# A change to a kernel

A Trainium2 kernel in Tile. Each change is traced through the code before it is run; then its result is given, and at the end why.

## The inputs

From the reference program:

~~~python
D_MODEL = 1024
BATCH = 1
SEQ = 1024
DEPTH = 2
DEC_BATCH = 1
DEC_SEQ = 512
PAST_LEN = 128
N_EVEN = (DEPTH + 1) // 2
N_ODD = DEPTH // 2
BLOCK = 128
ROPE_THETA = 10000.0
EPS = 1e-6
HEAD_DIM = 64
CONV_CH = D_MODEL // 2
CONV_WIDTH = 31
SWA_HEADS = (D_MODEL // 2) // HEAD_DIM
SWA_KV_HEADS = 2
WINDOW = 128
DIFF_HEADS = (D_MODEL // 2) // (2 * HEAD_DIM)
DIFF_WIDTH = DIFF_HEADS * 2 * HEAD_DIM
SSM_INNER = D_MODEL // 2
SSM_HEAD_DIM = 64
SSM_HEADS = SSM_INNER // SSM_HEAD_DIM
SSM_GROUPS = 2
SSM_STATE = 128
SSM_CONV = 5
SSM_CHUNK = 128
SSM_CONV_DIM = SSM_INNER + 2 * SSM_GROUPS * SSM_STATE
EVEN_SPLITS = (2 * CONV_CH, CONV_CH, SWA_HEADS * HEAD_DIM, SWA_KV_HEADS * HEAD_DIM,
               SWA_KV_HEADS * HEAD_DIM, SWA_HEADS * HEAD_DIM)
ODD_SPLITS = (DIFF_WIDTH, DIFF_WIDTH, DIFF_WIDTH, DIFF_WIDTH,
              SSM_INNER, SSM_CONV_DIM, SSM_HEADS, SSM_HEADS)
IN_EVEN = sum(EVEN_SPLITS)
IN_ODD = sum(ODD_SPLITS)
F32 = jnp.float32
~~~

The reference program's inputs, by name, type and shape:

~~~text
x_prompt: float32 [1, 1024, 1024]
x_sample: float32 [1, 512, 1024]
norm_g: float32 [2, 1024]
w_in0: float32 [1, 1024, 2816]
conv_w: float32 [1, 31, 512]
conv_b: float32 [1, 512]
conv_ln_g: float32 [1, 512]
conv_ln_b: float32 [1, 512]
sink: float32 [1, 8]
w_out0: float32 [1, 1024, 1024]
w_in1: float32 [1, 1024, 3600]
lambda_q1: float32 [1, 64]
lambda_k1: float32 [1, 64]
lambda_q2: float32 [1, 64]
lambda_k2: float32 [1, 64]
diff_norm_g: float32 [1, 128]
ssm_conv_w: float32 [1, 5, 1024]
ssm_conv_b: float32 [1, 1024]
dt_bias_f: float32 [1, 8]
dt_bias_b: float32 [1, 8]
a_log_f: float32 [1, 8]
a_log_b: float32 [1, 8]
d_skip: float32 [1, 8]
ssm_norm_g: float32 [1, 512]
w_out1: float32 [1, 1024, 1024]
final_norm_g: float32 [1024]
~~~

## The kernel

This version passes the check below.

~~~python
import math
from contextlib import ExitStack, nullcontext
import numpy as np
import concourse.bass as bass
import concourse.tile as tile
from concourse import mybir
from concourse._compat import with_exitstack
F32 = mybir.dt.float32
F32R = mybir.dt.float32r
AF = mybir.ActivationFunctionType
ALU = mybir.AluOpType
AX = mybir.AxisListType
PSUM = bass.MemoryType.PSUM
DRAM = bass.MemoryType.DRAM
P = 128
DM = 1024
KT = DM // P
CH = 512
EPS = 1e-6
BIG = -1e30
LAM_INIT = 0.8 - 0.6 * math.exp(-0.3 * 1)
PC_G0, PC_G1, PC_GF, PC_CB, PC_LG, PC_LB = 0, 8, 16, 24, 28, 32
PC_CW = 36
PC_SB = PC_CW + 124
PC_SW = PC_SB + 8
PC_DG = PC_SW + 40
PC_SG = PC_DG + 1
PC_DTB = PC_SG + 4
PC_AL = PC_DTB + 1
NPRM = PC_AL + 1
RW_SINK, RW_DS, RW_LAM = 0, 8, 16
NROW = 16 + 256
PHASES = {
    "A1": (dict(cs=2, a=2, xs=1, fir=3, y6=5), dict(pjx=4, msx=1)),
    "A2": (dict(raw=2, k4=3, v2=1, ct=9, ss=1, v4=1, m2=3, pT=3, pr=8, q6=2), dict(pjx=1, s1=3, trx=1)),
    "B1a": (dict(ct=5, ss=1, m2=4, a=3, y6=2), dict(pjx=5)),
    "B1b": (dict(rk=2, lk=4, cs=2, p4=4, x3=2, bc=2, xd=2, y=2, t=1, nx=4, pb=1, yc=2, zt=1), dict(sg=1, msx=2, trx=1)),
    "B2": (dict(k4=4, v2=1, v4=1, q6=2, raw=2, pr=4, m2=2, pT=2, ss=1, ct=2), dict(s1=4, msx=1)),
    "O1": (dict(m2=4, ct=8, ss=1), dict(pjx=5)),
}
SHARED = dict(wr=3, e2=4, bcs=1)
BANKS = dict(pj=1, tr=1, ms=1)
@with_exitstack
def trunk_kernel(ctx, tc, x_p, x_s, xt_p, xt_s, w0, w1, wdt, wo0, wo1, prm_d, row_d, cos_d, sin_d, cst_d, dlt_d, y_p, y_s):
    nc = tc.nc
    V, S, G, T_ = nc.vector, nc.scalar, nc.gpsimd, nc.tensor
    dma = nc.sync.dma_start
    def pool(name, bufs, **kw):
        return ctx.enter_context(tc.tile_pool(name=name, bufs=bufs, **kw))
    cp = pool("cp", 1)
    wp = pool("wp", 3)
    tp = pool("tp", 2)
    xp = pool("xp", 6)
    dp = pool("dp", 1, space=DRAM)
    pp = pool("pp", 1, space=PSUM)
    cnt = [0]
    def nm(s):
        cnt[0] += 1
        return f"{s}_{cnt[0]}"
    ph = {}
    def phase(name):
        if "stack" in ph:
            ph["stack"].close()
        st = ExitStack()
        if name is not None:
            ph["sb"], ph["ps"] = PHASES[name]
            kw = {} if not ph.get("on") else {"reuse_waits": "tile"}
            ph["on"] = True
            ph["sbp"] = {t: st.enter_context(tc.tile_pool(name=f"s{name}_{t}", bufs=1, **kw)) for t in ph["sb"]}
            ph["psp"] = {t: st.enter_context(tc.tile_pool(name=f"p{name}_{t}", bufs=1, space=PSUM, **kw))
                         for t in ph["ps"]}
        ph["stack"] = st
    def sb(tag, shape, dt=F32):
        if tag in SHARED:
            return wp.tile(list(shape), dt, tag=tag, name=nm(tag), bufs=SHARED[tag])
        return ph["sbp"][tag].tile(list(shape), dt, tag=tag, name=nm(tag), bufs=ph["sb"][tag])
    def pm(tag, shape=(P, CH)):
        extra = ph["ps"].get(tag + "x", 0)
        if extra:
            n = ph[tag] = (ph.get(tag, -1) + 1) % (BANKS[tag] + extra)
            if n >= BANKS[tag]:
                tag += "x"
        if tag in BANKS:
            return pp.tile(list(shape), F32, tag=tag, name=nm(tag), bufs=BANKS[tag])
        return ph["psp"][tag].tile(list(shape), F32, tag=tag, name=nm(tag), bufs=ph["ps"][tag])
    def x16():
        return xp.tile([P, KT, CH], F32R, tag="x16", name=nm("x16"))
    def tiny(n, tag, bufs=3):
        return tp.tile([P, n], F32, tag=tag, name=nm(tag), bufs=bufs)
    def const(shape, name, src=None, dt=F32):
        t = cp.tile(list(shape), dt, tag=name, name=name)
        if src is not None:
            dma(out=t, in_=src)
        return t
    def dram(shape, name, dt=F32):
        return dp.tile(list(shape), dt, tag=name, name=name)
    PAIR = (P, 2, CH)
    QUAD = (P, 4, P)
    HEADS = (P, 8, 64)
    prm = const([P, NPRM], "prm")
    cst = const([P, 5, P], "cst")
    ident = cst[:, 0, :]
    m_le, m_gt, m_ge, m_lt = (cst[:, i, :] for i in (1, 2, 3, 4))
    ones = const([P, P], "ones")
    V.memset(ones, 1.0)
    mean_w = const([P, P], "mean_w")
    V.memset(mean_w, 1.0 / 512)
    mhalf = const([P, 12], "mhalf")
    V.memset(mhalf, -0.5)
    SQ = [(x_p, y_p, 0, 2), (x_s, y_s, 2, 1)]
    XT = [xt_p, xt_s]
    CHUNKS = [(0, 0), (0, 1), (1, 0)]
    def xin(g):
        s, c = CHUNKS[g]
        return SQ[s][0].rearrange("(k p) t -> p k t", p=P)[:, :, c * CH:(c + 1) * CH]
    def yout(g):
        s, c = CHUNKS[g]
        return SQ[s][1].rearrange("(k p) t -> p k t", p=P)[:, :, c * CH:(c + 1) * CH]
    def pos(g):
        c = CHUNKS[g][1]
        return slice(c * CH, (c + 1) * CH)
    def tok(g):
        return slice(g * CH, (g + 1) * CH)
    TT = 3 * CH
    NBT = TT // P
    R = NBT * 8
    x1d = dram([P, KT, TT], "x1d")
    x2d = dram([P, KT, TT], "x2d")
    catd = [dram([P, KT, TT], f"cat{i}d") for i in range(2)]
    qd = [dram([4, P, TT], f"q{i}d") for i in range(2)]
    kd = [dram([1 if i == 0 else 4, P, TT], f"k{i}d") for i in range(2)]
    vd = [dram([1 if i == 0 else 4, P, NBT, P], f"v{i}d") for i in range(2)]
    gd = [dram([P, 4, TT], f"g{i}d") for i in range(4)]
    xbd = dram([P, NBT, 768], "xbd")
    bcd = dram([P, 4, TT], "bcd")
    pvd = dram([P, NBT, CH], "pvd")
    acd = dram([2, 3, R, P], "acd")
    nld = dram([2, NBT * 2, 12, P], "nld")
    def rstd_of(ssq, n, scale, eps=None):
        v = tiny(12, "v")
        if eps is None:
            V.tensor_scalar(out=v[:, 0:n], in0=ssq, scalar1=scale, scalar2=EPS, op0=ALU.mult, op1=ALU.add)
        else:
            V.scalar_tensor_tensor(out=v[:, 0:n], in0=ssq, scalar=scale, in1=eps, op0=ALU.mult, op1=ALU.add)
        r = tiny(12, "r")
        G.tensor_tensor(out=r[:, 0:n], in0=v[:, 0:n], in1=mhalf[:, 0:n], op=ALU.pow)
        return r
    def tok_sum(slabs, n=4, tag="ms"):
        acc = pm(tag, (P, 12))[:, 0:n]
        for t in range(n):
            for i, sl in enumerate(slabs):
                T_.matmul(acc[:, t:t + 1], sl[:, t * P:(t + 1) * P], ones[:, 0:1],
                          start=(i == 0), stop=(i == len(slabs) - 1))
        return acc
    def tok_bcast(r, n=4, copy=True):
        bc = pm("ms", (P, n * P))
        for t in range(n):
            ph["last"] = T_.matmul(bc[:, t * P:(t + 1) * P], r[:, t:t + 1].to_broadcast([P, P]), ident,
                                   start=True, stop=True)
        if not copy:
            return bc
        o = sb("bcs", (P, n * P))
        S.activation(out=o, in_=bc, func=AF.Copy)
        return o
    def split_into(x, xh, xl, eng, g=None):
        if g is None:
            S.activation(out=xh, in_=x, func=AF.Copy)
            eng.tensor_tensor(out=xl, in0=x, in1=xh.bitcast(F32), op=ALU.subtract)
        else:
            S.activation(out=xh, in_=x, func=AF.Copy, scale=g)
            V.scalar_tensor_tensor(out=xl, in0=x, scalar=g, in1=xh.bitcast(F32), op0=ALU.mult, op1=ALU.subtract)
    def scaled(x, gcol, k, bc, n=2):
        for i in range(n):
            V.scalar_tensor_tensor(out=x[:, i, :], in0=x[:, i, :], scalar=prm[:, gcol + k + i:gcol + k + i + 1],
                                   in1=bc, op0=ALU.mult, op1=ALU.mult)
    def wide(tag="y6"):
        return sb(tag, (P, 3, CH)) if tag == "y6" else sb("a", (P, 3, CH + 30))[:, :, 0:CH]
    def tok_load(g):
        sq, c = CHUNKS[g]
        if g:
            slot = xp.tile([P, 4, DM], F32, tag="x16", name=nm("x16"))
        xt = []
        for t in range(4):
            if g:
                xt.append(slot[:, t, :])
            else:
                xt.append(sb("cs", (P, DM)) if t < 2 else
                          sb("a", (P, 3, CH + 30)).rearrange("p g t -> p (g t)")[:, 0:DM])
            dma(out=xt[t], in_=XT[sq][c * CH + t * P:c * CH + (t + 1) * P, :])
        return xt
    def tok_ssq(xt):
        ssq = tiny(12, "ssq")[:, 0:4]
        for t in range(4):
            S.activation(out=xt[t], in_=xt[t], func=AF.Square, accum_out=ssq[:, t:t + 1])
        return ssq
    def x_load(g, ks):
        x, n = [], 3
        for k in range(ks.start, ks.stop, n):
            m = min(n, ks.stop - k)
            t = wide()[:, 0:m, :]
            dma(out=t, in_=xin(g)[:, k:k + m, :])
            x += [(t, k, m)]
        return x
    def norm_first(x, ssq, copy=True):
        bc = tok_bcast(rstd_of(ssq, 4, 1.0 / DM), 4, copy)
        gate_ins.append(ph["last"])
        xh, xl = x16(), x16()
        for t, k, n in x:
            for i in range(n):
                scaled(t[:, i:i + 1, :], PC_G0, k + i, bc, 1)
                split_into(t[:, i, :], xh[:, k + i, :], xl[:, k + i, :], G if (k + i) // 3 == 1 else V)
        return xh, xl
    gate_ins = []
    HK = KT // 2
    def load_w(src, n=P, order=(0, 1), early=False):
        r = {}
        for i in order:
            if early:
                raw = sb("xs", (P, HK, P))
                wh, wl = (sb("fir", (P, HK, P), F32R) for _ in range(2))
            else:
                raw = sb("wr", (P, HK, P))[:, :, 0:n]
                wh, wl = (wp.tile([P, HK, P], F32R, tag=tg, name=nm(tg))[:, :, 0:n] for tg in ("wh", "wl"))
            dma(out=raw, in_=src[:, HK * i:HK * i + HK, :])
            S.activation(out=wh, in_=raw, func=AF.Copy)
            G.tensor_tensor(out=wl, in0=raw, in1=wh.bitcast(F32), op=ALU.subtract)
            r[i] = (wh, wl)
        return r
    def proj(w, x, m=P, ks=tuple(range(KT)), after=None, k0=0):
        xh, xl = x
        acc = pm("pj")[0:m, :]
        for k in ks:
            wh, wl = w[k // HK]
            kk = k % HK
            with nullcontext() if after is None or k < k0 else tc.issue_after(after.ins):
                T_.matmul(acc, wh[:, kk, :], xh[:, k, :], start=(k == ks[0]), stop=False)
                T_.matmul(acc, wh[:, kk, :], xl[:, k, :], start=False, stop=False)
                T_.matmul(acc, wl[:, kk, :], xh[:, k, :], start=False, stop=(k == ks[-1]))
        return acc
    phase("A1")
    s = [tok_ssq(tok_load(0))]
    dma(out=prm, in_=prm_d)
    x = [x_load(0, range(0, 3))]
    dma(out=cst, in_=cst_d[:, 0:5, :])
    wg = load_w(w0[1], order=(0,))
    x[0] += x_load(0, range(3, 8))
    wg.update(load_w(w0[1], order=(1,)))
    wv = load_w(w0[0], order=(0,))
    wv.update(load_w(w0[0], order=(1,), early=True))
    xt = [tok_load(1)]
    x += [x_load(1, range(8))]
    xt += [tok_load(2)]
    s += [tok_ssq(xt[0])]
    xn = [norm_first(x[0], s[0], False), norm_first(x[1], s[1])]
    s += [tok_ssq(xt[1])]
    xn += [norm_first(x_load(2, range(8)), s[2])]
    w_first = wg, wv
    rows = const([P, 16], "rows", row_d[0, 0:16].partition_broadcast(P))
    cs_ = {}
    def load_cs():
        for n, src in (("cos", cos_d), ("sin", sin_d)):
            cs_[n] = sb("cs", (P, 1024))
            dma(out=cs_[n], in_=src)
    cr = const([P, 3, P], "cr", dt=F32R)
    ngt = sb("fir", (P, 2, P))
    dma(out=ngt, in_=cst_d[:, 5:7, :])
    V.tensor_copy(out=cr[:, 0, :], in_=ident)
    V.tensor_copy(out=cr[:, 1:3, :], in_=ngt)
    ident_r, neg_lo, neg_hi = cr[:, 0, :], cr[:, 1, :], cr[:, 2, :]
    cwh = const([P, 4, 32], "cwh")
    V.memset(cwh, 0.0)
    V.tensor_scalar(out=cwh[:, :, 0:31], in0=prm[:, PC_CW:PC_CW + 124].rearrange("p (j t) -> p j t", j=4), scalar1=0.5,
                    scalar2=None, op0=ALU.mult)
    cws = const([P, 4, 16], "cws")
    V.tensor_tensor(out=cws, in0=cwh[:, :, 0::2], in1=cwh[:, :, 1::2], op=ALU.add)
    cb2 = const([P, 4], "cb2")
    V.tensor_scalar(out=cb2, in0=prm[:, PC_CB:PC_CB + 4], scalar1=2.0, scalar2=None, op0=ALU.mult)
    dgs = const([P, 1], "dgs")
    V.tensor_scalar(out=dgs, in0=prm[:, PC_DG:PC_DG + 1], scalar1=1.0 - LAM_INIT, scalar2=None, op0=ALU.mult)
    nsink = const([P, 8], "nsink")
    V.tensor_scalar(out=nsink, in0=rows[:, RW_SINK:RW_SINK + 8], scalar1=-1.0, scalar2=None, op0=ALU.mult)
    acoef = const([40, 1], "acoef")
    S.activation(out=acoef, in_=prm[0:40, PC_AL:PC_AL + 1], func=AF.Exp)
    V.tensor_scalar(out=acoef, in0=acoef, scalar1=-1.0, scalar2=None, op0=ALU.mult)
    lt0 = sb("fir", (P, 2, 2, 64))
    dma(out=lt0.rearrange("p a b d -> p (a b d)"), in_=row_d[0, RW_LAM:RW_LAM + 256].partition_broadcast(P))
    lpr = sb("fir", (P, 2, 64))
    V.tensor_tensor(out=lpr, in0=lt0[:, :, 0, :], in1=lt0[:, :, 1, :], op=ALU.mult)
    ls = const([P, 2], "ls")
    V.tensor_reduce(out=ls, in_=lpr, axis=AX.X, op=ALU.add)
    S.activation(out=ls, in_=ls, func=AF.Exp)
    nlam = const([P, 1], "nlam")
    V.tensor_tensor(out=nlam, in0=ls[:, 1:2], in1=ls[:, 0:1], op=ALU.subtract)
    V.tensor_scalar(out=nlam, in0=nlam, scalar1=-LAM_INIT, scalar2=None, op0=ALU.add)
    rk, lk, cyc = [], [], {"n": -1}
    def load_rk():
        t = sb("p4", (P, 768))[0:35]
        dma(out=t, in_=dlt_d)
        for i in range(4):
            if i < 2:
                r = sb("rk", (35, 8, P), F32R)
                for h in range(2):
                    V.tensor_copy(out=r[:, 4 * h:4 * h + 4, :], in_=t[:, 0:512].rearrange("p (a b) -> p a b", a=4))
                rk.append(r)
            l = sb("lk", (35, 2, P), F32R)
            V.tensor_copy(out=l, in_=t[:, 512:768].rearrange("p (a b) -> p a b", a=2))
            lk.append(l)
    def gate(acc, dst):
        t = sb("e2", (P, CH))
        S.activation(out=t, in_=acc, func=AF.Silu)
        dma(out=dst, in_=t)
    def gate2(acc, dst):
        t = sb("e2", (P, CH))
        S.activation(out=t, in_=acc, func=AF.Tanh, scale=0.5)
        V.scalar_tensor_tensor(out=t, in0=t, scalar=1.0, in1=acc, op0=ALU.add, op1=ALU.mult)
        dma(out=dst, in_=t)
    def rope(acc, scale, g, dst):
        cs = pos(g)
        r, rs = sb("e2", (P, CH)), sb("e2", (P, CH))
        S.activation(out=r, in_=acc, func=AF.Copy, scale=scale)
        for b in range(4):
            o = b ^ 1
            dma(out=rs[32 * b:32 * b + 32, :], in_=r[32 * o:32 * o + 32, :])
        V.tensor_tensor(out=r, in0=r, in1=cs_["cos"][:, cs], op=ALU.mult)
        G.tensor_tensor(out=rs, in0=rs, in1=cs_["sin"][:, cs], op=ALU.mult)
        V.tensor_tensor(out=r, in0=r, in1=rs, op=ALU.add)
        dma(out=dst[:, tok(g)], in_=r)
    def to_tok(src, n=4):
        pt = pm("tr", (P, n, P))
        for t in range(n):
            T_.transpose(pt[:, t, :], src[:, t * P:(t + 1) * P], ident)
        return pt
    def vproj(acc, g, dst):
        vt = sb("e2", (P, CH))
        S.activation(out=vt, in_=acc, func=AF.Copy)
        pt = to_tok(vt)
        vo = sb("e2", QUAD)
        S.activation(out=vo, in_=pt, func=AF.Copy)
        dma(out=dst[:, 4 * g:4 * g + 4, :], in_=vo)
    def each(w, fn):
        for g in range(3):
            fn(proj(w, xn[g]), g)
    def padded(pad):
        a = sb("a", (P, 3, CH + 2 * pad))
        for g, o in ((0, 0), (1, pad + CH), (2, 0), (2, pad + CH)):
            V.memset(a[:, g, o:o + pad], 0.0)
        return a
    def halo(a, pad):
        V.tensor_copy(out=a[:, 0, pad + CH:2 * pad + CH], in_=a[:, 1, pad:2 * pad])
        V.tensor_copy(out=a[:, 1, 0:pad], in_=a[:, 0, CH:CH + pad])
    GO = (2, 0, 1)
    cv, cvs = [], {}
    def glu_units(j):
        st_ = {}
        def one(g):
            if g == 0:
                st_["w"] = (load_w(w0[2 * j + 1]), load_w(w0[2 * j])) if j else w_first
                st_["a"] = padded(15)
            wg, wv = st_["w"]
            th = sb("e2", (P, CH))
            S.activation(out=th, in_=proj(wg, xn[g]), func=AF.Tanh, scale=0.5)
            V.scalar_tensor_tensor(out=st_["a"][:, g, 15:15 + CH], in0=th, scalar=1.0, in1=proj(wv, xn[g], after=gate_ins[g + 1] if j == 0 and g < 2 else None, k0=(2, 4, 0)[g]),
                                   op0=ALU.add, op1=ALU.mult)
        return st_, [lambda g=g: one(g) for g in range(3)]
    def conv_units(j, st_):
        def begin():
            a = st_["a"]
            halo(a, 15)
            xs = sb("xs", (P, 3, 271))
            V.tensor_tensor(out=xs, in0=a[:, :, 0::2], in1=a[:, :, 1::2], op=ALU.add)
            st_["xs"] = xs
            f = [sb("fir", (P, 3, n)) for n in (256, 257, 256)]
            st_["f"] = f
            V.tensor_scalar(out=f[0], in0=a[:, :, 1:512:2], scalar1=cwh[:, j, 0:1],
                            scalar2=prm[:, PC_CB + j:PC_CB + j + 1], op0=ALU.mult, op1=ALU.add)
            V.tensor_scalar(out=f[1], in0=a[:, :, 0:513:2], scalar1=cwh[:, j, 1:2], scalar2=None, op0=ALU.mult)
            V.tensor_scalar(out=f[2], in0=xs[:, :, 0:256], scalar1=cws[:, j, 0:1], scalar2=cb2[:, j:j + 1],
                            op0=ALU.mult, op1=ALU.add)
        def taps(s0, s1):
            a, xs, f = st_["a"], st_["xs"], st_["f"]
            for t in range(s0, s1):
                V.scalar_tensor_tensor(out=f[0], in0=a[:, :, 2 * t + 1:2 * t + 512:2], scalar=cwh[:, j, 2 * t:2 * t + 1],
                                       in1=f[0], op0=ALU.mult, op1=ALU.add)
                if t < 15:
                    V.scalar_tensor_tensor(out=f[1], in0=a[:, :, 2 * t:2 * t + 513:2],
                                           scalar=cwh[:, j, 2 * t + 1:2 * t + 2], in1=f[1], op0=ALU.mult, op1=ALU.add)
                V.scalar_tensor_tensor(out=f[2], in0=xs[:, :, t:t + 256], scalar=cws[:, j, t:t + 1],
                                       in1=f[2], op0=ALU.mult, op1=ALU.add)
        def end():
            f = st_["f"]
            y = sb("y6", (P, 3, CH))
            V.tensor_tensor(out=y[:, :, 1::2], in0=f[0], in1=f[1][:, :, 1:257], op=ALU.add)
            V.tensor_tensor(out=f[0], in0=f[0], in1=f[1][:, :, 0:256], op=ALU.add)
            V.tensor_tensor(out=y[:, :, 0::2], in0=f[2], in1=f[0], op=ALU.subtract)
            cv.append(y)
            if j == 1:
                cvs["s"] = wide()
            if j:
                V.tensor_tensor(out=cvs["s"], in0=cv[0] if j == 1 else cvs["s"], in1=y, op=ALU.add)
        return [begin] + [lambda i=i: taps(i, i + 3) for i in range(1, 16, 3)] + [end]
    def conv_ln():
        sm = cvs["s"]
        for g in GO:
            mu = pm("ms")
            T_.matmul(mu, mean_w, sm[:, g, :], start=True, stop=True)
            for j in range(4):
                y = cv[j][:, g, :]
                V.tensor_tensor(out=y, in0=y, in1=mu, op=ALU.subtract)
                sq = sm[:, g, :] if j == 0 else sb("fir", (P, CH))
                S.activation(out=sq, in_=y, func=AF.Square)
                if j:
                    V.tensor_tensor(out=sm[:, g, :], in0=sm[:, g, :], in1=sq, op=ALU.add)
            bc = tok_bcast(rstd_of(tok_sum([sm[:, g, :]], 4, "tr"), 4, 1.0 / 512), 4, False)
            for j in range(4):
                y = cv[j][:, g, :]
                V.tensor_tensor(out=y, in0=y, in1=bc, op=ALU.mult)
                S.activation(out=y, in_=y, func=AF.Silu, scale=prm[:, PC_LG + j:PC_LG + j + 1],
                             bias=prm[:, PC_LB + j:PC_LB + j + 1])
        for j in range(4):
            dma(out=catd[0][:, j, :], in_=cv[j].rearrange("p g t -> p (g t)"))
    def load_k(src, t0, T):
        kk = []
        for t in range(2):
            lr = slice(64 - 64 * t, 128 - 64 * t)
            raw = sb("raw", (P, T))
            for a in range(2):
                dma(out=raw[64 * a:64 * a + 64], in_=src[64 * t:64 * t + 64, t0:t0 + T])
            kt = sb("k4", (P, T), F32R)
            S.activation(out=kt, in_=raw, func=AF.Copy)
            G.tensor_tensor(out=kt[lr], in0=raw[lr], in1=kt[lr].bitcast(F32), op=ALU.subtract)
            kk.append(kt)
        return kk
    def load_q(n, srcs):
        raw = sb("raw", (P, 2, n))
        for t in range(2):
            for a in range(2):
                srcs(raw[64 * a:64 * a + 64, t], t)
        q = sb("q6", (P, 3, n), F32R)
        S.activation(out=q[:, 0:2], in_=raw, func=AF.Copy)
        for t in range(2):
            hr = slice(64 * t, 64 * t + 64)
            G.tensor_tensor(out=q[hr, 2], in0=raw[hr, t], in1=q[hr, t].bitcast(F32), op=ALU.subtract)
        return q
    def swa_units(s):
        _, _, g0, ncs = SQ[s]
        t0, T = g0 * CH, ncs * CH
        NB = T // P
        st_ = {}
        def start():
            st_["k"] = load_k(kd[0][0], t0, T)
            vt = sb(f"v{NB // 2}", (P, NB, P))
            dma(out=vt, in_=vd[0][0, :, t0 // P:t0 // P + NB, :])
            st_["v"] = vt
        def block(b):
            kk, vtok = st_["k"], st_["v"]
            k0, k1 = max(b - 1, 0), min(b + 2, NB)
            nk = k1 - k0
            tq = slice(t0 + b * P, t0 + (b + 1) * P)
            q = load_q(CH, lambda d, t: dma(out=d.rearrange("p (j t) -> p j t", j=4),
                                            in_=qd[0][:, 64 * t:64 * t + 64, tq].rearrange("j p t -> p j t")))
            q = q.rearrange("p g (j t) -> p g j t", j=4)
            nmx = tiny(8, "nmx")
            oacc = pm("ms", QUAD)
            for g in range(2):
                hr = slice(64 * g, 64 * g + 64)
                hs = slice(4 * g, 4 * g + 4)
                den = tiny(4, "den")
                prs = []
                for j in range(4):
                    o = pm("s1")[:, 0:nk * P]
                    T_.matmul(o, q[:, g, j, :], kk[g][:, k0 * P:k1 * P], start=True, stop=False)
                    T_.matmul(o, q[hr, 2, j, :], kk[g][hr, k0 * P:k1 * P], start=False, stop=False)
                    if k0 < b:
                        T_.matmul(o[:, 0:P], ident_r, neg_lo, start=False, stop=(k1 == b + 1))
                    if k1 > b + 1:
                        T_.matmul(o[:, (nk - 1) * P:nk * P], ident_r, neg_hi, start=False, stop=True)
                    mx = nmx[:, 4 * g + j:4 * g + j + 1]
                    V.tensor_reduce(out=mx, in_=o, axis=AX.X, op=ALU.max, negate=True)
                    V.tensor_tensor(out=mx, in0=mx, in1=nsink[:, 4 * g + j:4 * g + j + 1], op=ALU.min)
                    pr = sb("pr", (P, 384))[:, 0:nk * P]
                    S.activation(out=pr, in_=o, func=AF.Exp, bias=mx, accum_out=den[:, j:j + 1])
                    prs.append(pr)
                es = tiny(4, "es")
                V.tensor_tensor(out=es, in0=nmx[:, hs], in1=rows[:, RW_SINK + 4 * g:RW_SINK + 4 * g + 4], op=ALU.add)
                S.activation(out=es, in_=es, func=AF.Exp)
                V.tensor_tensor(out=den, in0=den, in1=es, op=ALU.add)
                V.reciprocal(out=den, in_=den)
                for j in range(4):
                    G.tensor_scalar(out=prs[j], in0=prs[j], scalar1=den[:, j:j + 1], scalar2=1.0, op0=ALU.mult,
                                    op1=ALU.mult)
                for kb in range(nk):
                    pt = pm("tr", QUAD)
                    for j in range(4):
                        T_.transpose(pt[:, j, :], prs[j][:, kb * P:(kb + 1) * P], ident)
                    pT = sb("pT", QUAD)
                    if kb % 2 == 1:
                        S.activation(out=pT, in_=pt, func=AF.Copy)
                    else:
                        V.tensor_copy(out=pT, in_=pt)
                    T_.matmul(oacc[hr], vtok[:, k0 + kb, hr], pT, start=(kb == 0), stop=(kb == nk - 1))
            ot = sb("m2", QUAD)
            S.activation(out=ot, in_=oacc, func=AF.Copy)
            dma(out=catd[0][:, 4:8, tq], in_=ot)
        return [start] + [lambda b=b: block(b) for b in range(NB)]
    KO = {4: tuple(range(8)), 0: (4, 5, 6, 7, 0, 1, 2, 3)}
    def cat_load(cat, gts, g, gcol=None):
        xh, xl = x16(), x16()
        for k in KO[0 if gcol else 4]:
            t = sb("ct", (P, CH))
            dma(out=t, in_=cat[:, k, tok(g)])
            if k in gts:
                u = sb("ct", (P, CH))
                dma(out=u, in_=gts[k][:, k % 4, tok(g)])
                V.scalar_tensor_tensor(out=t, in0=t, scalar=0.5, in1=u, op0=ALU.mult, op1=ALU.mult)
            gk = None if gcol is None or k < 4 else prm[:, gcol + k - 4:gcol + k - 3]
            split_into(t, xh[:, k, :], xl[:, k, :], V if k % 3 else G, gk)
        return xh, xl
    def out_units(wo, load, res, spill, g, k0):
        st_ = {}
        def begin():
            st_["c"] = load()
        def tile_(j):
            w = load_w(wo[j], P, (0, 1) if k0 else (1, 0))
            rt = sb("e2", (P, CH))
            dma(out=rt, in_=res(g, j))
            V.tensor_tensor(out=rt, in0=proj(w, st_["c"], P, KO[k0]), in1=rt, op=ALU.add)
            dma(out=spill[:, j, tok(g)], in_=rt)
            if j == 0:
                st_["ss"] = sb("ss", (P, CH))
                S.activation(out=st_["ss"], in_=rt, func=AF.Square)
            else:
                sq = sb("m2", (P, CH))
                S.activation(out=sq, in_=rt, func=AF.Square)
                V.tensor_tensor(out=st_["ss"], in0=st_["ss"], in1=sq, op=ALU.add)
        return st_, [begin] + [lambda j=j: tile_(j) for j in range(KT)]
    def out_norm(st_, spill, g, gcol, last):
        bc = tok_bcast(rstd_of(tok_sum([st_["ss"]]), 4, 1.0 / DM))
        if not last:
            xh, xl = x16(), x16()
        for k in range(KT):
            t = sb("ct", (P, CH))
            dma(out=t, in_=spill[:, k, tok(g)])
            V.scalar_tensor_tensor(out=t, in0=t, scalar=prm[:, gcol + k:gcol + k + 1], in1=bc, op0=ALU.mult, op1=ALU.mult)
            if last:
                dma(out=yout(g)[:, k, :], in_=t)
            else:
                split_into(t, xh[:, k, :], xl[:, k, :], V if k % 3 else G)
        if not last:
            xn[g] = (xh, xl)
    def xbc(j):
        w = load_w(w1[j])
        a = padded(2)
        for g in GO:
            S.activation(out=a[:, g, 2:2 + CH], in_=proj(w, xn[g]), func=AF.Copy)
        halo(a, 2)
        acc = sb("y6", (P, 3, CH))
        wc = PC_SW + 5 * j
        V.tensor_scalar(out=acc, in0=a[:, :, 0:CH], scalar1=prm[:, wc:wc + 1],
                        scalar2=prm[:, PC_SB + j:PC_SB + j + 1], op0=ALU.mult, op1=ALU.add)
        for t in range(1, 5):
            V.scalar_tensor_tensor(out=acc, in0=a[:, :, t:t + CH],
                                   scalar=prm[:, wc + t:wc + t + 1], in1=acc, op0=ALU.mult, op1=ALU.add)
        S.activation(out=acc, in_=acc, func=AF.Silu)
        if j >= 4:
            dma(out=bcd[:, j - 4, :], in_=acc.rearrange("p g t -> p (g t)"))
        if j < 6:
            for g in range(3):
                pt = to_tok(acc[:, g, :])
                vo = sb("m2", QUAD)
                S.activation(out=vo, in_=pt, func=AF.Copy)
                dma(out=xbd[:, 4 * g:4 * g + 4, j * P:(j + 1) * P], in_=vo)
    a_t = cp.tile([P, 2, NBT, 8], F32, tag="a_t", name="a_t")
    d_t = cp.tile([P, 2, NBT, 8], F32, tag="d_t", name="d_t")
    ed = cp.tile([P, 2, 3, NBT, 8], F32, tag="ed", name="ed")
    def dtproj():
        wd = load_w(wdt, 40)
        xb, e, u = (sb("a", (P, 3, CH))[0:40] for _ in range(3))
        for g in GO:
            V.tensor_scalar(out=xb[:, g, :], in0=proj(wd, xn[g], 40), scalar1=prm[0:40, PC_DTB:PC_DTB + 1], scalar2=None,
                            op0=ALU.add)
        V.scalar_tensor_tensor(out=e, in0=xb, scalar=-1.0, in1=xb, op0=ALU.mult, op1=ALU.max)
        S.activation(out=e, in_=e, func=AF.Exp, scale=-1.0)
        V.tensor_scalar(out=u, in0=e, scalar1=1.0, scalar2=None, op0=ALU.add)
        V.scalar_tensor_tensor(out=e, in0=u, scalar=-1.0, in1=e, op0=ALU.add, op1=ALU.subtract)
        S.activation(out=u, in_=u, func=AF.Ln)
        V.tensor_tensor(out=u, in0=u, in1=e, op=ALU.subtract)
        V.scalar_tensor_tensor(out=u, in0=xb, scalar=0.0, in1=u, op0=ALU.max, op1=ALU.add)
        V.tensor_scalar(out=e, in0=u, scalar1=acoef, scalar2=None, op0=ALU.mult)
        for g in range(3):
            for src, dst in ((u, d_t), (e, a_t)):
                pt = pm("tr", (P, 4, 40))
                for t in range(4):
                    T_.transpose(pt[:, t, :], src[:, g, t * P:(t + 1) * P], ident[0:40, 0:40])
                for f in range(2):
                    V.tensor_copy(out=dst[:, f, 4 * g:4 * g + 4, :], in_=pt[:, :, 32 * f:32 * f + 8])
        for f, mats in enumerate(((m_le, m_gt, ones), (m_ge, m_lt, ones))):
            pd = pm("tr", (P, 3, NBT, 8))
            for i, m in enumerate(mats):
                T_.matmul(pd[:, i], m, a_t[:, f], start=True, stop=True)
            S.activation(out=ed[:, f], in_=pd, func=AF.Exp)
        V.tensor_tensor(out=ed[:, :, 1], in0=ed[:, :, 1], in1=d_t, op=ALU.mult)
        for f in range(2):
            pc = pm("tr", (P, 2, P))[0:R]
            T_.matmul(pc[:, 0, :], a_t[:, f], m_le if f == 0 else m_ge, start=True, stop=True)
            T_.transpose(pc[:, 1, :], d_t[:, f].rearrange("p b h -> p (b h)"), ident)
            ac = sb("m2", (P, 2, P))[0:R]
            V.tensor_copy(out=ac[:, 0, :], in_=pc[:, 0, :])
            V.tensor_scalar(out=ac[:, 1, :], in0=pc[:, 1, :], scalar1=1e-37, scalar2=None, op0=ALU.max)
            S.activation(out=ac[:, 1, :], in_=ac[:, 1, :], func=AF.Ln)
            V.tensor_tensor(out=ac[:, 1, :], in0=ac[:, 1, :], in1=ac[:, 0, :], op=ALU.subtract)
            pr = sb("a", (P, 2, 3, P), F32R)[0:R]
            for i in range(3):
                V.tensor_copy(out=pr[:, :, i, :], in_=ac)
                if i < 2:
                    V.tensor_tensor(out=ac, in0=ac, in1=pr[:, :, i, :].bitcast(F32), op=ALU.subtract)
            prf = pr.bitcast(F32)
            for i in range(3):
                dma(out=acd[f, i], in_=prf[:, 0, i, :])
                dma(out=nld[f, :, 4 * i:4 * i + 4, :], in_=prf[:, 1, i, :])
    def bch(a):
        return a.unsqueeze(2).to_broadcast([P, 8, 64])
    def ssd_units(s):
        _, _, g0, ncs = SQ[s]
        b0, NB = g0 * 4, ncs * 4
        st_ = {"prev": None}
        def load_x(b):
            t = sb("x3", (P, 768))
            dma(out=t, in_=xbd[:, b0 + b, :])
            return t
        def state(xb, b, f):
            xd = sb("xd", HEADS)
            G.tensor_tensor(out=xd, in0=xb[:, 0:512].rearrange("p (h d) -> p h d", h=8), in1=bch(ed[:, f, 1, b0 + b, :]),
                            op=ALU.mult)
            acc = pm("ms", HEADS)
            for g in range(2):
                T_.matmul(acc[:, 4 * g:4 * g + 4, :], xb[:, 512 + P * g:512 + P * g + P], xd[:, 4 * g:4 * g + 4, :],
                          start=True, stop=True)
            nx = sb("nx", HEADS)
            if st_["prev"] is None:
                V.tensor_copy(out=nx, in_=acc)
            else:
                V.tensor_tensor(out=nx, in0=st_["prev"], in1=bch(ed[:, f, 2, b0 + b, :]), op=ALU.mult)
                V.tensor_tensor(out=nx, in0=nx, in1=acc, op=ALU.add)
            st_["prev"] = nx
        def back(b):
            if b == NB - 1:
                st_["prev"] = None
            state(load_x(b), b, 1)
            dma(out=pvd[:, b0 + b - 1, :], in_=st_["prev"].rearrange("p h d -> p (h d)"))
        def main(b):
            if b == 0:
                st_["prev"] = None
            xb = load_x(b)
            bc = sb("bc", QUAD)
            dma(out=bc, in_=bcd[:, :, (b0 + b) * P:(b0 + b + 1) * P])
            x8 = xb[:, 0:512].rearrange("p (h d) -> p h d", h=8)
            es = []
            for f in range(2):
                c = cyc["n"] = (cyc["n"] + 1) % 4
                sg = pm("sg", (P, 8, P))
                r = rk[c % 2]
                G.dma_start(out=r[32:35], in_=acd[f, :, 8 * (b0 + b):8 * (b0 + b) + 8, :])
                G.dma_start(out=lk[c][0:12], in_=nld[f, 2 * (b0 + b):2 * (b0 + b) + 2].rearrange("a r l -> r a l"))
                for h in range(2):
                    o = sg[:, 4 * h:4 * h + 4, :]
                    T_.matmul(o, lk[c][:, h, :], r[:, 4 * h:4 * h + 4, :], start=True, stop=False)
                    T_.matmul(o, ident_r, (neg_lo if f == 0 else neg_hi).unsqueeze(1).to_broadcast([P, 4, P]),
                              start=False, stop=True)
                e = sb("p4", (P, 8, P))
                S.activation(out=e, in_=sg, func=AF.Exp)
                es.append(e)
            V.tensor_tensor(out=es[0], in0=es[0], in1=es[1], op=ALU.add)
            cb = pm("tr", (P, 2, P))
            for g in range(2):
                T_.matmul(cb[:, g, :], bc[:, g, :], bc[:, 2 + g, :], start=True, stop=True)
            mv = es[0].rearrange("p (g h) l -> p g h l", g=2)
            V.tensor_tensor(out=mv, in0=mv, in1=cb.unsqueeze(2).to_broadcast([P, 2, 4, P]), op=ALU.mult)
            y = sb("y", HEADS)
            G.tensor_tensor(out=y, in0=x8, in1=bch(rows[:, RW_DS:RW_DS + 8]), op=ALU.mult)
            yd = pm("ms", HEADS)
            for h in range(8):
                T_.matmul(yd[:, h, :], es[0][:, h, :], x8[:, h, :], start=True, stop=True)
            V.tensor_tensor(out=y, in0=y, in1=yd, op=ALU.add)
            prevs = [st_["prev"], None]
            if b < NB - 1:
                pb = sb("pb", HEADS)
                dma(out=pb, in_=pvd[:, b0 + b, :].rearrange("p (h d) -> p h d", h=8))
                prevs[1] = pb
            for f in range(2):
                if prevs[f] is None:
                    continue
                yo = pm("ms", HEADS)
                for g in range(2):
                    T_.matmul(yo[:, 4 * g:4 * g + 4, :], bc[:, 2 + g, :], prevs[f][:, 4 * g:4 * g + 4, :],
                              start=True, stop=True)
                t = sb("t", HEADS)
                V.tensor_tensor(out=t, in0=yo, in1=bch(ed[:, f, 0, b0 + b, :]), op=ALU.mult)
                V.tensor_tensor(out=y, in0=y, in1=t, op=ALU.add)
            if b < NB - 1:
                state(xb, b, 0)
            pt = to_tok(y.rearrange("p h d -> p (h d)"))
            ts = slice((b0 + b) * P, (b0 + b + 1) * P)
            z = sb("zt", QUAD)
            dma(out=z, in_=gd[2][:, :, ts])
            yc = sb("yc", QUAD)
            V.tensor_tensor(out=yc, in0=pt, in1=z, op=ALU.mult)
            S.activation(out=z, in_=yc, func=AF.Square)
            bcp = tok_bcast(rstd_of(tok_sum([z[:, j, :] for j in range(4)], 1), 1, 1.0 / 512), 1, False)
            V.tensor_tensor(out=yc, in0=yc, in1=bcp.unsqueeze(1).to_broadcast([P, 4, P]), op=ALU.mult)
            dma(out=catd[1][:, 4:8, ts], in_=yc)
        return [lambda b=b: back(b) for b in range(NB - 1, 0, -1)] + [lambda b=b: main(b) for b in range(NB)]
    def diff_units(s, h, cs=None):
        _, _, g0, ncs = SQ[s]
        t0, T = g0 * CH, ncs * CH
        NB = T // P
        st_ = {}
        def start():
            st_["k"] = load_k(kd[1][h], t0, T)
            vt = sb(f"v{NB // 2}", (P, NB, P))
            dma(out=vt, in_=vd[1][h, :, t0 // P:t0 // P + NB, :])
            st_["v"] = vt
        def block(b):
            kk, vtok = st_["k"], st_["v"]
            if b % 4 == 0:
                st_["q"] = load_q(CH, lambda d, t: dma(out=d, in_=qd[1][h, 64 * t:64 * t + 64,
                                                                         t0 + b * P:t0 + b * P + CH]))
                st_["o"], st_["e"] = sb("m2", (P, CH)), tiny(4, "e4")
            q = st_["q"]
            qs = slice((b % 4) * P, (b % 4 + 1) * P)
            nmx, den = tiny(2, "nmx2"), tiny(4, "den4").rearrange("p (t c) -> p t c", t=2)
            prs = []
            for t in range(2):
                hr = slice(64 * t, 64 * t + 64)
                scs, mx = [], tiny(2, "mx2")
                for kc in range(ncs):
                    ks = slice(kc * CH, (kc + 1) * CH)
                    o = pm("s1")
                    T_.matmul(o, q[:, t, qs], kk[t][:, ks], start=True, stop=False)
                    T_.matmul(o, q[hr, 2, qs], kk[t][hr, ks], start=False, stop=True)
                    V.tensor_reduce(out=mx[:, kc:kc + 1] if ncs > 1 else nmx[:, t:t + 1], in_=o, axis=AX.X, op=ALU.max,
                                    negate=True)
                    scs.append(o)
                if ncs > 1:
                    V.tensor_tensor(out=nmx[:, t:t + 1], in0=mx[:, 0:1], in1=mx[:, 1:2], op=ALU.min)
                pr = sb("pr", (P, ncs, CH))
                for kc in range(ncs):
                    S.activation(out=pr[:, kc, :], in_=scs[kc], func=AF.Exp, bias=nmx[:, t:t + 1],
                                 accum_out=den[:, t, kc:kc + 1])
                prs.append(pr)
            if ncs > 1:
                V.tensor_tensor(out=den[:, :, 0], in0=den[:, :, 0], in1=den[:, :, 1], op=ALU.add)
            den = den[:, :, 0]
            V.tensor_scalar(out=st_["e"][:, b % 4:b % 4 + 1], in0=den[:, 0:1], scalar1=den[:, 0:1], scalar2=EPS,
                            op0=ALU.mult, op1=ALU.mult)
            V.reciprocal(out=den[:, 1:2], in_=den[:, 1:2])
            V.scalar_tensor_tensor(out=den[:, 1:2], in0=den[:, 1:2], scalar=nlam, in1=den[:, 0:1], op0=ALU.mult,
                                   op1=ALU.mult)
            V.scalar_tensor_tensor(out=prs[0], in0=prs[1], scalar=den[:, 1:2], in1=prs[0], op0=ALU.mult, op1=ALU.add)
            oacc = pm("ms", (P, P))
            for kc in range(ncs):
                pt = to_tok(prs[0][:, kc, :])
                pT = sb("pT", QUAD)
                S.activation(out=pT, in_=pt, func=AF.Copy)
                for i in range(4):
                    kt = 4 * kc + i
                    T_.matmul(oacc, vtok[:, kt, :], pT[:, i, :], start=(kt == 0), stop=(kt == NB - 1))
            S.activation(out=st_["o"][:, qs], in_=oacc, func=AF.Copy)
            if b % 4 == 3:
                o = st_["o"]
                g = g0 + b // 4
                sq = sb("m2", (P, CH))
                S.activation(out=sq, in_=o, func=AF.Square)
                bc = tok_bcast(rstd_of(tok_sum([sq]), 4, 1.0 / P, st_["e"]))
                V.scalar_tensor_tensor(out=o, in0=o, scalar=dgs, in1=bc, op0=ALU.mult, op1=ALU.mult)
                dma(out=catd[1][:, h, tok(g)], in_=o)
        return [start] + [lambda b=b: block(b) for b in (range(NB) if cs is None else range(4 * cs, 4 * cs + 4))]
    def merge(a, f):
        na, nf, j = len(a), len(f), 0
        for i, u in enumerate(a):
            u()
            while j < nf and (j + 1) * na <= (i + 1) * nf:
                f[j]()
                j += 1
        for u in f[j:]:
            u()
    def tile_units(i, w, fn, order=(2, 0, 1)):
        st_ = {}
        def one(g):
            if g == order[0]:
                st_["w"] = load_w(w[i])
            fn(proj(st_["w"], xn[g]), g)
        return [lambda g=g: one(g) for g in order]
    N3 = (0, 1, 2)
    def kqv0(i):
        if i == 0:
            return tile_units(8, w0, lambda acc, g: rope(acc, 1.0, g, kd[0][0]), N3)
        if i == 1:
            return tile_units(9, w0, lambda acc, g: vproj(acc, g, vd[0][0]), N3)
        return tile_units(8 + i, w0, lambda acc, g: rope(acc, 0.125, g, qd[0][i - 2]), N3)
    def ag(j):
        return tile_units(18 + j, w0, lambda acc, g: gate2(acc, gd[0][:, j, tok(g)]), N3)
    def bg(j, order=N3):
        return tile_units(14 + j, w0, lambda acc, g: gate2(acc, gd[1][:, j, tok(g)]), order)
    def run(us):
        for u in us:
            u()
    gl = [glu_units(j) for j in range(4)]
    cu = [conv_units(j, gl[j][0]) for j in range(4)]
    run(gl[0][1])
    load_cs()
    q = [kqv0(i) for i in range(6)]
    merge(gl[1][1] + q[0], cu[0])
    merge(gl[2][1] + q[1], cu[1])
    merge(gl[3][1] + q[2], cu[2])
    merge(q[3] + q[4] + q[5], cu[3])
    conv_ln()
    run(ag(0) + ag(1))
    phase("A2")
    res0 = lambda g, j: xin(g)[:, j, :]
    so = [out_units(wo0, lambda g=g: cat_load(catd[0], {k: gd[k // 4] for k in range(8)}, g), res0, x1d, g, 4) for g in range(3)]
    uS, uP = swa_units(1), swa_units(0)
    merge(uS + uP[:2], ag(2) + ag(3) + bg(0) + bg(1) + bg(2, (2,)) + bg(3, (2,)) + so[2][1][:1])
    merge(uP[2:5], bg(2, (0, 1)) + bg(3, (0, 1)))
    merge(uP[5:6], so[2][1][1:])
    out_norm(so[2][0], x1d, 2, PC_G1, False)
    merge(uP[6:], so[0][1][:6])
    run(so[0][1][6:])
    phase("B1a")
    run(so[1][1][:1])
    out_norm(so[0][0], x1d, 0, PC_G1, False)
    run(so[1][1][1:])
    out_norm(so[1][0], x1d, 1, PC_G1, False)
    dtproj()
    for j in range(8):
        xbc(j)
    def kqv1(h):
        return (tile_units(8 + 3 * h, w1, lambda acc, g: rope(acc, 1.0, g, kd[1][h]))
                + tile_units(9 + 3 * h, w1, lambda acc, g: rope(acc, 0.125, g, qd[1][h]))
                + tile_units(10 + 3 * h, w1, lambda acc, g: vproj(acc, g, vd[1][h])))
    def zg(j):
        return tile_units(20 + j, w1, lambda acc, g: gate(acc, gd[2][:, j, tok(g)]))
    def cg(h):
        return tile_units(24 + h, w1, lambda acc, g: gate2(acc, gd[3][:, h, tok(g)]))
    run(zg(0) + zg(1) + zg(2) + zg(3))
    phase("B1b")
    load_cs()
    load_rk()
    sS, sP = ssd_units(1), ssd_units(0)
    units = []
    for i in range(0, 16):
        units += sP[i:i + 1] + (sS[i // 2:i // 2 + 1] if i % 2 == 0 else [])
    fl = kqv1(0) + kqv1(1) + kqv1(2) + kqv1(3)
    merge(units[:11], fl[:6])
    merge(units[11:], fl[6:])
    phase("B2")
    res1 = lambda g, j: x1d[:, j, tok(g)]
    so = [out_units(wo1, lambda g=g: cat_load(catd[1], {k: gd[3] for k in range(4)}, g, PC_SG), res1, x2d, g, 0) for g in range(3)]
    dS, dP = [], []
    for h in range(4):
        dS += diff_units(1, h)
        dP += diff_units(0, h)
    merge(dS, cg(0) + cg(1))
    merge(dP[:18], cg(2) + cg(3))
    merge(dP[18:], so[2][1])
    run(so[0][1][:1])
    run(so[1][1][:1])
    out_norm(so[2][0], x2d, 2, PC_GF, True)
    run(so[0][1][1:])
    phase("O1")
    out_norm(so[0][0], x2d, 0, PC_GF, True)
    run(so[1][1][1:])
    out_norm(so[1][0], x2d, 1, PC_GF, True)
    phase(None)
def _tiles(w, cols):
    n = len(cols) // 128
    a = np.asarray(w)[:, cols].reshape(8, 128, n, 128)
    return np.ascontiguousarray(a.transpose(2, 1, 0, 3))
def _cols(v):
    return np.asarray(v).reshape(-1, 128).T
def _rope_tables():
    inv = (np.float32(1.0) / np.power(np.float32(10000.0), np.arange(0, 64, 2, dtype=np.float32) / np.float32(64)))
    f = np.arange(1024, dtype=np.float32)[:, None] * inv.astype(np.float32)[None, :]
    c, s = np.cos(f.astype(np.float64)).T, np.sin(f.astype(np.float64)).T
    cos = np.concatenate([c, c, c, c], axis=0).astype(np.float32)
    sin = np.concatenate([-s, s, -s, s], axis=0).astype(np.float32)
    return np.ascontiguousarray(cos), np.ascontiguousarray(sin)
def _consts():
    i = np.arange(128)
    r, c = i[:, None], i[None, :]
    big = np.float32(BIG)
    m = [r == c, r <= c, r > c, r >= c, r < c]
    m = [a.astype(np.float32) for a in m]
    m.append(np.where(c < r, big, np.float32(0)))
    m.append(np.where(c > r, big, np.float32(0)))
    return np.ascontiguousarray(np.stack(m, axis=1).astype(np.float32))
def _delta():
    d = np.zeros((35, 6, 128), np.float32)
    for i in range(3):
        for h in range(4):
            d[4 * i + h, h] = 1.0
    d[32:35, 4:6] = 1.0
    return np.ascontiguousarray(d.reshape(35, 768))
def kernel(**inputs):
    import concourse.bacc as _bacc
    from concourse.bass_utils import run_bass_kernel_spmd as _run
    inp = {k: np.asarray(v) for k, v in inputs.items()}
    ar = np.arange
    w_in0, w_in1 = inp["w_in0"][0], inp["w_in1"][0]
    o_ag, o_q, o_k, o_v, o_bg = 1024, 1536, 2048, 2176, 2304
    hp = np.concatenate([np.concatenate([64 * j + ar(64), 64 * (4 + j) + ar(64)]) for j in range(4)])
    c0 = []
    for j in range(4):
        c0 += [128 * j + ar(128), 512 + 128 * j + ar(128)]
    c0 += [o_k + ar(128), o_v + ar(128), o_q + hp, o_bg + hp, o_ag + ar(512)]
    c1 = [2560 + ar(1024)]
    for h in range(4):
        c1 += [512 + 128 * h + ar(128), 128 * h + ar(128), 1024 + 128 * h + ar(128)]
    c1 += [2048 + ar(512), 1536 + ar(512)]
    w_dt = np.zeros((128, 8, 40), np.float32)
    for f in range(2):
        w_dt[:, :, 32 * f:32 * f + 8] = w_in1[:, 3584 + 8 * f:3592 + 8 * f].reshape(8, 128, 8).transpose(1, 0, 2)
    wo0 = inp["w_out0"][0][np.concatenate([ar(512), 512 + hp])]
    wo1 = inp["w_out1"][0]
    prm = np.zeros((128, NPRM), np.float32)
    prm[:, PC_G0:PC_G0 + 8] = _cols(inp["norm_g"][0])
    prm[:, PC_G1:PC_G1 + 8] = _cols(inp["norm_g"][1])
    prm[:, PC_GF:PC_GF + 8] = _cols(inp["final_norm_g"])
    prm[:, PC_CB:PC_CB + 4] = _cols(inp["conv_b"][0])
    prm[:, PC_LG:PC_LG + 4] = _cols(inp["conv_ln_g"][0])
    prm[:, PC_LB:PC_LB + 4] = _cols(inp["conv_ln_b"][0])
    for j in range(4):
        prm[:, PC_CW + 31 * j:PC_CW + 31 * j + 31] = inp["conv_w"][0][:, 128 * j:128 * j + 128].T
    prm[:, PC_SB:PC_SB + 8] = _cols(inp["ssm_conv_b"][0])
    for j in range(8):
        prm[:, PC_SW + 5 * j:PC_SW + 5 * j + 5] = inp["ssm_conv_w"][0][:, 128 * j:128 * j + 128].T
    prm[:, PC_DG] = inp["diff_norm_g"][0]
    prm[:, PC_SG:PC_SG + 4] = _cols(inp["ssm_norm_g"][0])
    prm[0:8, PC_DTB], prm[32:40, PC_DTB] = inp["dt_bias_f"][0], inp["dt_bias_b"][0]
    prm[0:8, PC_AL], prm[32:40, PC_AL] = inp["a_log_f"][0], inp["a_log_b"][0]
    row = np.concatenate([inp["sink"][0], inp["d_skip"][0], inp["lambda_q1"][0], inp["lambda_k1"][0],
                          inp["lambda_q2"][0], inp["lambda_k2"][0]])[None]
    cos, sin = _rope_tables()
    arrays = {
        "in_xp": np.ascontiguousarray(inp["x_prompt"][0].T),
        "in_xs": np.ascontiguousarray(inp["x_sample"][0].T),
        "in_tp": np.ascontiguousarray(inp["x_prompt"][0]),
        "in_ts": np.ascontiguousarray(inp["x_sample"][0]),
        "in_w0": _tiles(w_in0, np.concatenate(c0)),
        "in_w1": _tiles(w_in1, np.concatenate(c1)),
        "in_wdt": w_dt,
        "in_wo0": _tiles(wo0, ar(1024)),
        "in_wo1": _tiles(wo1, ar(1024)),
        "in_prm": prm,
        "in_row": np.ascontiguousarray(row.astype(np.float32)),
        "in_cos": cos,
        "in_sin": sin,
        "in_cst": _consts(),
        "in_dlt": _delta(),
    }
    nc = _bacc.Bacc("TRN2", target_bir_lowering=False, num_devices=1, dynamic_dma_scratch_size=4096)
    args = [nc.dram_tensor(k, v.shape, mybir.dt.from_np(v.dtype), kind="ExternalInput").ap() for k, v in arrays.items()]
    for k, n in (("out_p", 1024), ("out_s", 512)):
        args.append(nc.dram_tensor(k, (1024, n), F32, kind="ExternalOutput").ap())
    with tile.TileContext(nc, schedule_with_timeline_sim=True) as tc:
        trunk_kernel(tc, *args)
    r = _run(nc, [arrays], core_ids=[0]).results[0]
    return (np.ascontiguousarray(r["out_p"].T)[None], np.ascontiguousarray(r["out_s"].T)[None])
~~~

## The check

Each version is built for the chip and then run in the instruction-level simulator with its race detector on. The run must end, and the outputs must be finite and agree with the reference within bounds. A version can fail by a data race, a semaphore race, a deadlock, NaN or inf, wrong values, a read of memory that it has not written, or a refusal by the build. The simulator fills memory that was never written with NaN and refuses most reads of bytes that still belong to an earlier tile. Tile gives a tile its slot at its first write; tiles of one tag take their slots in the order in which the code first writes them, while other ready work may be reordered; a deadlock over slots is found when the kernel is built.

## Change 1, to the kernel above

~~~diff
--- before.py
+++ after.py
@@ -33,7 +33,7 @@
 PHASES = {
     "A1": (dict(cs=2, a=2, xs=1, fir=3, y6=5), dict(pjx=4, msx=1)),
     "A2": (dict(raw=2, k4=3, v2=1, ct=9, ss=1, v4=1, m2=3, pT=3, pr=8, q6=2), dict(pjx=1, s1=3, trx=1)),
-    "B1a": (dict(ct=5, ss=1, m2=4, a=3, y6=2), dict(pjx=5)),
+    "B1a": (dict(ct=5, ss=1, m2=4, a=3, y6=2, dt=3), dict(pjx=4, msx=1)),
     "B1b": (dict(rk=2, lk=4, cs=2, p4=4, x3=2, bc=2, xd=2, y=2, t=1, nx=4, pb=1, yc=2, zt=1), dict(sg=1, msx=2, trx=1)),
     "B2": (dict(k4=4, v2=1, v4=1, q6=2, raw=2, pr=4, m2=2, pT=2, ss=1, ct=2), dict(s1=4, msx=1)),
     "O1": (dict(m2=4, ct=8, ss=1), dict(pjx=5)),
@@ -574,7 +574,7 @@
     ed = cp.tile([P, 2, 3, NBT, 8], F32, tag="ed", name="ed")
     def dtproj():
         wd = load_w(wdt, 40)
-        xb, e, u = (sb("a", (P, 3, CH))[0:40] for _ in range(3))
+        xb, e, u = (sb("dt", (P, 3, CH))[0:40] for _ in range(3))
         for g in GO:
             V.tensor_scalar(out=xb[:, g, :], in0=proj(wd, xn[g], 40), scalar1=prm[0:40, PC_DTB:PC_DTB + 1], scalar2=None,
                             op0=ALU.add)
@@ -588,19 +588,19 @@
         V.tensor_scalar(out=e, in0=u, scalar1=acoef, scalar2=None, op0=ALU.mult)
         for g in range(3):
             for src, dst in ((u, d_t), (e, a_t)):
-                pt = pm("tr", (P, 4, 40))
+                pt = pm("ms", (P, 4, 40))
                 for t in range(4):
                     T_.transpose(pt[:, t, :], src[:, g, t * P:(t + 1) * P], ident[0:40, 0:40])
                 for f in range(2):
                     V.tensor_copy(out=dst[:, f, 4 * g:4 * g + 4, :], in_=pt[:, :, 32 * f:32 * f + 8])
         for f, mats in enumerate(((m_le, m_gt, ones), (m_ge, m_lt, ones))):
-            pd = pm("tr", (P, 3, NBT, 8))
+            pd = pm("ms", (P, 3, NBT, 8))
             for i, m in enumerate(mats):
                 T_.matmul(pd[:, i], m, a_t[:, f], start=True, stop=True)
             S.activation(out=ed[:, f], in_=pd, func=AF.Exp)
         V.tensor_tensor(out=ed[:, :, 1], in0=ed[:, :, 1], in1=d_t, op=ALU.mult)
         for f in range(2):
-            pc = pm("tr", (P, 2, P))[0:R]
+            pc = pm("ms", (P, 2, P))[0:R]
             T_.matmul(pc[:, 0, :], a_t[:, f], m_le if f == 0 else m_ge, start=True, stop=True)
             T_.transpose(pc[:, 1, :], d_t[:, f].rearrange("p b h -> p (b h)"), ident)
             ac = sb("m2", (P, 2, P))[0:R]
@@ -608,7 +608,7 @@
             V.tensor_scalar(out=ac[:, 1, :], in0=pc[:, 1, :], scalar1=1e-37, scalar2=None, op0=ALU.max)
             S.activation(out=ac[:, 1, :], in_=ac[:, 1, :], func=AF.Ln)
             V.tensor_tensor(out=ac[:, 1, :], in0=ac[:, 1, :], in1=ac[:, 0, :], op=ALU.subtract)
-            pr = sb("a", (P, 2, 3, P), F32R)[0:R]
+            pr = sb("dt", (P, 2, 3, P), F32R)[0:R]
             for i in range(3):
                 V.tensor_copy(out=pr[:, :, i, :], in_=ac)
                 if i < 2:
@@ -821,10 +821,10 @@
     uS, uP = swa_units(1), swa_units(0)
     merge(uS + uP[:2], ag(2) + ag(3) + bg(0) + bg(1) + bg(2, (2,)) + bg(3, (2,)) + so[2][1][:1])
     merge(uP[2:5], bg(2, (0, 1)) + bg(3, (0, 1)))
-    merge(uP[5:6], so[2][1][1:])
+    so[0][1][0]()
+    merge(uP[5:], so[2][1][1:]+so[0][1][1:3])
     out_norm(so[2][0], x1d, 2, PC_G1, False)
-    merge(uP[6:], so[0][1][:6])
-    run(so[0][1][6:])
+    run(so[0][1][3:])
     phase("B1a")
     run(so[1][1][:1])
     out_norm(so[0][0], x1d, 0, PC_G1, False)
~~~

### Trace

1. The hunks in order.
   - PHASES["B1a"] gains SBUF tag `dt=3`, drops `pjx` from 5 to 4 and adds `msx=1`.
   - `dtproj` takes `xb, e, u` from tag `dt` instead of `a`.
   - Three PSUM tiles in `dtproj` (`pt`, `pd`, `pc`) move from tag `tr` to `ms`.
   - `pr` in `dtproj` moves from `a` to `dt`.
   - The end of A2 changes: `so[0][1][0]()` (the `cat_load` of chunk 0) now precedes `merge(uP[5:], so[2][1][1:]+so[0][1][1:3])`, then `out_norm(so[2]...)`, then `run(so[0][1][3:])`. Tags touched include `x16`, `ct`, `ss`, `m2`, `e2`, `pj`, `ms`.

2. PSUM count in B1a: `BANKS` gives pj, tr and ms one bank each, plus pjx 4 and msx 1, which is 8. The Trainium skill's PSUM page gives 8 banks per partition, so the count is exact. `pd` is 3·12·8 = 288 fp32, `pc` 256 and `pt` 160, each within one bank of 512.

3. Does `pm("ms")` find its pool? `extra = ph["ps"].get("msx", 0)` is 1, so n alternates 0, 1 over `BANKS["ms"] + 1` = 2. n=0 uses `pp`, n=1 uses `ph["psp"]["msx"]`, which `phase` opens. The `pj` rotation is modulo 5, with n≥1 going to `pjx`. Names resolve, and `tr` still serves `to_tok` in `xbc`.

4. `dt` slots. The first trip takes xb, e, u: 3·512·4 = 6144 bytes in three slots. xb is last read by the op with `scalar=0.0 ... op0=ALU.max`; u and e are last read by the transposes. `pr` for f=0 (2·3·128·4 = 3072 bytes) can take xb's slot, and f=1 any freed one. All readers of each `pr` are the subtract and the `acd`/`nld` DMAs, which wait on nothing in the other `pr`. Rows 0:40 and 0:R are written before they are read, by the same statements as earlier. Three slots suffice.

5. Space. B1a adds 18432 bytes. Its phase tags total ct 10240 + ss 2048 + m2 8192 + a about 18.6K + y6 12288 + dt 18432, roughly 69.8K. A2, with the same shared pools, totals raw 8192 + k4 12288 + v2 2048 + v4 4096 + ct 18432 + ss 2048 + m2 6144 + pT 6144 + pr 12288 + q6 12288 = 83968. B1a is smaller than the phase already fitting, and `phase` closes the old stack first.

6. Does the early `cat_load` for chunk 0 read rows not yet written? It reads `catd[0][:, k, tok(0)]`, tokens 0–511. Channels 0–3 come from `conv_ln`. Channels 4–7 come from blocks 0–3 of `swa_units(0)`, which are uP[1]..uP[4], since uP[0] is `start`. `merge(uS + uP[:2], ...)` emits block 0 and `merge(uP[2:5], ...)` emits blocks 1, 2, 3. The gates at g=0 come from `ag(0..3)`, `bg(0)`, `bg(1)` with all g, then `bg(2, (0, 1))` and `bg(3, (0, 1))` in that same merge. Every writer precedes the read in code, so the tracked DRAM dependencies order them.

7. `x16` has 6 slots. At `so[0][1][0]()`, c2 holds 2; the other 4 hold xn[0] and xn[1], last read by `bg(3, (0, 1))`, already emitted. c0 takes 2 when they free. `out_norm(so[2])` takes 2 more, making 6 with c2 still held. In B1a, c1 can take c2's pair, and chunk 0's new pair fits whichever is free. No pair waits on its own successor.

8. The merge by hand: na=4 (blocks 4–7), nf = 8+2 = 10. After i=0, j reaches 2; after i=1, 5; after i=2, 7; after i=3, 10. So uP[8] is followed by so[2] tile 7, so[0] tile 0 and so[0] tile 1. Tiles 2–7 remain in `so[0][1][3:]`; all eight are run once, in order.

9. Suspicion: `ss=1` in A2. so[0] tile 0 does `st_["ss"] = sb("ss", ...)` and `S.activation(out=st_["ss"], ...)`, but so[2]'s `ss` is still to be read by `tok_sum([st_["ss"]])` in the later `out_norm(so[2])`. Can that close a cycle? The write of ss0 must await release of ss2, hence the 16 matmuls of that `tok_sum`. Those matmuls need ss2, complete after so[2] tile 7; `ones`; and an `ms` bank, whose previous user is block 7's `oacc`, emitted earlier.

10. Does anything on that path need ss0? Tile 0 adds into `rt` and sends `spill` before ss0, so its `pj` bank and its weights are released without it; `rt` alone stays held, since the Square reads it. Tile 1's `sq` (m2) waits in `V.tensor_tensor(out=st_["ss"], ...)`. That pins one of 3 `m2` and one of 4 `e2`. The `tok_sum` uses neither, and nor do the following `v`, `r`, `bcs`, `x16` and `ct` tiles. Block 7's `ot` in `m2` precedes tile 1's `sq` in the code. Only ss0, then the add in tile 1, are held back; the `tok_sum` matmuls are ready work that the scheduler may place ahead. First writes within `ss` stay ordered ss2, ss0. The edges run ss2 → tok_sum → release → ss0, with no edge back. This closes only because the scheduler is not bound to the code's order across different tags.

11. Does ss0 ever overwrite ss2 too soon? Its slot is granted on the release, which depends on all accessors of ss2, the `tok_sum` matmuls included. The Python closures keep `so[2]` and `so[0]` in separate `st_` dictionaries, so `out_norm` takes the right tile.

12. Other A2 tags: `ct` has 9 slots, with at most two used per k in `cat_load`, each freed by `split_into`; `out_norm(so[2])` takes them later. No new operand type reaches an engine: `dtproj` keeps its PSUM reads on V and S, never on GpSimd, which the Trainium skill says cannot touch PSUM. Arithmetic is unchanged in value.

13. Weighing: the riskiest new access is the write of so[0]'s `ss` into the sole slot ahead of the code that reads so[2]'s. It closes on `tok_sum([st_["ss"]])` depending on nothing of so[0]; a scheduler that stopped there would give a build-time deadlock, the main residual risk. Space, banks, chunk-0 reads and `x16` all close. The forecast is a pass.

Verdict before the run: it passes the check (chance of passing: 66 in 100).

### Result

The version passed the check.

## Why change 1 passed

A near version produced NaN or inf:

~~~text
NonfiniteError: cat0d_82 has 16384 nan elements, 25%
~~~

From that version to this one (the hunks that bear on the fault; 6 others are left out):

~~~diff
--- before.py
+++ after.py
@@ -821,10 +821,9 @@
     uS, uP = swa_units(1), swa_units(0)
     merge(uS + uP[:2], ag(2) + ag(3) + bg(0) + bg(1) + bg(2, (2,)) + bg(3, (2,)) + so[2][1][:1])
-    merge(uP[2:4], bg(2, (0, 1)) + bg(3, (0, 1)))
+    merge(uP[2:5], bg(2, (0, 1)) + bg(3, (0, 1)))
     so[0][1][0]()
-    merge(uP[4:6], so[2][1][1:])
+    merge(uP[5:], so[2][1][1:]+so[0][1][1:3])
     out_norm(so[2][0], x1d, 2, PC_G1, False)
-    merge(uP[6:], so[0][1][1:6])
-    run(so[0][1][6:])
+    run(so[0][1][3:])
     phase("B1a")
     run(so[1][1][:1])
~~~

The place most easily broken is the early `so[0][1][0]()`, which calls `cat_load(catd[0], ..., 0)` and reads `cat[:, k, tok(0)]`, tokens 0 to 511, before the rest of `swa_units(0)` is emitted. Channels 4 to 7 of those tokens are written by `dma(out=catd[0][:, 4:8, tq], in_=ot)` in blocks 0 to 3, which are `uP[1]` to `uP[4]`, since `uP[0]` is `start`. Here `merge(uP[2:5], ...)` emits block 3 before the load, so Tile sees a write followed by a read and orders them.

The near version has `merge(uP[2:4], ...)`, then the load, then `merge(uP[4:6], ...)`. Block 3 is therefore written after the read in code order, and no dependency can make the read wait for it. Its message fits: block 3 covers 128 of 512 tokens, which is 25%, and 128 partitions × 128 tokens is 16384 elements, block 3's quarter of one k slice that `cat_load` reads from `catd[0]`. That the slice is one of channels 4 to 7 is likely; the message does not name it. The deciding rule, that a read depends only on writes already traced, comes from the code order and this message together.

The second risk, `ss=1`, closes because `tok_sum([st_["ss"]])` for chunk 2 needs nothing held behind chunk 0's `ss`.

On a chip. No chip run of this version is shown, and a pass in the simulator leaves that open.

The trace in hindsight. Step 6 decided it: it counted `uP[1]..uP[4]` as the writers of tokens 0 to 511 and found all emitted first.

Step 12 is false in "with at most two used per k in `cat_load`, each freed by `split_into`": for gated k, `u` is freed by the `scalar_tensor_tensor` that reads it, and only `t` by `split_into`.

Step 9 is false in "the 16 matmuls of that `tok_sum`": `tok_sum([st_["ss"]])` has one slab and n = 4, so it emits 4 matmuls. The dependency argument does not change.

Steps 9 and 10 rested on a guess that the scheduler lets the later `tok_sum` pass the blocked `ss` write. The pass settles that the build finds no deadlock there, and that space and banks fit.

To carry over. When a load from a DRAM scratch tensor is moved earlier among units, list the units that write each token of its range and check that every one is emitted before the load.
